# A change to a kernel

A Trainium2 kernel in Tile for eight cores. Each change is traced through the code before it is run; then its result is given, and at the end why.

## The inputs

From the reference program:

~~~python
D_MODEL = 1024
BATCH = 1
SEQ = 1024
DEPTH = 1
MIX_WIDTH = D_MODEL
POOL_WIDTH = MIX_WIDTH // 2
POOL_WINDOWS = (2, 4, 8, 16)
N_POOL_GROUPS = len(POOL_WINDOWS)
POOL_GROUP_WIDTH = POOL_WIDTH // N_POOL_GROUPS
ATTN_WIDTH = MIX_WIDTH - POOL_WIDTH
HEAD_DIM = 64
N_HEADS = ATTN_WIDTH // HEAD_DIM
IN_WIDTH = POOL_WIDTH + 3 * ATTN_WIDTH + N_HEADS
D_FF = 4 * D_MODEL
BLOCK_Q = 128
LN_EPS = 1e-5
NEG_INF = -1e30
ALPHA = float((2.0 * DEPTH) ** 0.25)
BETA = float((8.0 * DEPTH) ** -0.25)
kernel_name = "hybrid_pool_fox_postnorm_trunk"
_drawn_inputs = setup_float32
def setup_float32(seed: int = 0) -> dict:
    key = jax.random.key(0)
    ks = jax.random.split(key, 12)
    f32 = jnp.float32
    x = jax.random.normal(ks[0], (BATCH, SEQ, D_MODEL), f32)
    w_in = jax.random.normal(ks[1], (DEPTH, D_MODEL, IN_WIDTH), f32) * D_MODEL ** -0.5
    col_scale = np.ones((IN_WIDTH,), np.float32)
    col_scale[:POOL_WIDTH] = BETA
    col_scale[POOL_WIDTH + 2 * ATTN_WIDTH:POOL_WIDTH + 3 * ATTN_WIDTH] = BETA
    w_in = w_in * jnp.asarray(col_scale)
    b_f = 3.0 + 0.5 * jax.random.normal(ks[2], (DEPTH, N_HEADS), f32)
    pool_w = jax.random.normal(ks[3], (DEPTH, N_POOL_GROUPS, POOL_GROUP_WIDTH, POOL_GROUP_WIDTH), f32) * POOL_GROUP_WIDTH ** -0.5
    pool_scale = 1.0 + 0.1 * jax.random.normal(ks[4], (DEPTH, POOL_WIDTH), f32)
    w_out = jax.random.normal(ks[5], (DEPTH, MIX_WIDTH, D_MODEL), f32) * (MIX_WIDTH ** -0.5 * BETA)
    ln1_g = 1.0 + 0.05 * jax.random.normal(ks[6], (DEPTH, D_MODEL), f32)
    ln1_b = 0.02 * jax.random.normal(ks[7], (DEPTH, D_MODEL), f32)
    w_mlp1 = jax.random.normal(ks[8], (DEPTH, D_MODEL, D_FF), f32) * D_MODEL ** -0.5
    w_mlp2 = jax.random.normal(ks[9], (DEPTH, D_FF, D_MODEL), f32) * (D_FF ** -0.5 * BETA)
    ln2_g = 1.0 + 0.05 * jax.random.normal(ks[10], (DEPTH, D_MODEL), f32)
    ln2_b = 0.02 * jax.random.normal(ks[11], (DEPTH, D_MODEL), f32)
    return {"x": x, "w_in": w_in, "b_f": b_f, "pool_w": pool_w, "pool_scale": pool_scale,
            "w_out": w_out, "ln1_g": ln1_g, "ln1_b": ln1_b, "w_mlp1": w_mlp1,
            "w_mlp2": w_mlp2, "ln2_g": ln2_g, "ln2_b": ln2_b}
def setup_float32(seed=0):
    import zlib
    import numpy as np
    out = dict(_drawn_inputs(seed))
    spreads = {}
    factors = {'b_f': 32.216, 'pool_scale': 3.062, 'ln1_b': 2.752, 'ln2_b': 2.835}
    for name, (base, spread) in spreads.items():
        noise = np.random.default_rng([zlib.crc32(name.encode()), seed]).standard_normal(out[name].shape)
        drawn = base * np.exp(spread * noise) if base else spread * noise
        out[name] = __import__('jax').numpy.asarray(drawn.astype(out[name].dtype))
    for name, factor in factors.items():
        out[name] = (out[name] * factor).astype(out[name].dtype)
    return out
def setup_inputs():
    return {k: jnp.asarray(v).astype(jnp.bfloat16) for k, v in setup_float32(0).items()}
~~~

## The kernel

This version passes the check below.

~~~python
import concourse.bass as bass
import concourse.tile as tile
from concourse import mybir
ACT = mybir.ActivationFunctionType
ALU = mybir.AluOpType
AX = mybir.AxisListType
BF = mybir.dt.bfloat16
F32 = mybir.dt.float32
I32 = mybir.dt.int32
GROUP = [list(range(8))]
ALPHA = float(2.0 ** 0.25)
EPS = 1e-5
NEG = -1e30
ALL = ("core_a", "core_b", "hbm")
NC = 4
def input_shard_spec():
    return {
        "b_f": (None, ALL),
        "pool_w": (None, ("core_a", "core_b"), None, "hbm"),
        "pool_scale": (None, ALL),
        "w_out": (None, None, ALL),
        "ln1_g": (None, ALL),
        "ln1_b": (None, ALL),
        "w_mlp1": (None, None, ALL),
        "w_mlp2": (None, ALL, None),
    }
def kernel(tc, ins, outs):
    nc = tc.nc
    ds = bass.ds
    x = ins["x"][0]
    w_in, w_out = ins["w_in"][0], ins["w_out"][0]
    b_f, pool_w, pool_scale = ins["b_f"][0], ins["pool_w"][0], ins["pool_scale"][0]
    g1, b1, g2, b2 = (ins[k][0] for k in ("ln1_g", "ln1_b", "ln2_g", "ln2_b"))
    w1, w2 = ins["w_mlp1"][0], ins["w_mlp2"][0]
    out = outs[0][0]
    from contextlib import ExitStack
    es = ExitStack()
    sb = es.enter_context(tc.tile_pool(name="sb", bufs=1))
    pp = es.enter_context(tc.tile_pool(name="pp", bufs=2, space=bass.MemoryType.PSUM))
    nc.scalar.preload_act_table_set("natural_log_exp_and_others")
    E = mybir.EngineType
    es.enter_context(tc.manual_schedule(engines={E.PE, E.DVE, E.Activation, E.Pool}))
    wz = sb.tile([128, 512], BF, name="wz")
    nc.vector.memset(wz[:], 0.0)
    ident = sb.tile([128, 128], BF, name="ident")
    nc.gpsimd.memset(ident[:], 1.0)
    nc.gpsimd.affine_select(out=ident[:], in_=ident[:], compare_op=ALU.is_equal, fill=0.0, base=0, pattern=[[-1, 128]], channel_multiplier=1)
    xs = [sb.tile([128, 1024], BF, name=f"xs{i}") for i in range(8)]
    wqk = sb.tile([128, 8, 128], BF, name="wqk")
    wvf = sb.tile([128, 8, 65], BF, name="wvf")
    wu = sb.tile([128, 8, 128], BF, name="wu")
    pw = sb.tile([128, 64], BF, name="pw")
    bf_t = sb.tile([128, 1], BF, name="bf_t")
    cols = sb.tile([128, 3], BF, name="cols")
    wo = sb.tile([128, 8, 128], BF, name="wo")
    w1s = sb.tile([128, 8, 512], BF, name="w1s")
    w2s = sb.tile([128, 4, 1024], BF, name="w2s")
    gb2 = sb.tile([4, 2, 256], BF, name="gb2")
    win_v = w_in.rearrange("(c p) n -> p c n", p=128)
    vpid = nc.vector.partition_id()
    wtab = sb.tile([128, 4, 3], F32, name="wtab")
    for g in range(4):
        wn = 2 << g
        for i, val in enumerate((float(wn), 1.0 / wn, float(wn - 128))):
            nc.vector.memset(wtab[:, g, i:i + 1], val)
    wsel = sb.tile([128, 3], F32, name="wsel")
    nc.vector.tensor_copy(wsel[:].unsqueeze(1), wtab[:, ds(vpid // 2, 1), :])
    def ldx(i):
        nc.sync.dma_start(xs[i][:], x[128 * i:128 * i + 128, :])
    ldx(0)
    nc.sync.dma_start(bf_t[:], b_f.unsqueeze(0).to_broadcast([128, 1]))
    ldx(1)
    pid = nc.sync.partition_id()
    nc.sync.dma_start(wvf[:, :, 0:64], win_v[:, :, ds(pid * 64 + 1536, 64)])
    nc.sync.dma_start(wvf[:, :, 64:65], win_v[:, :, ds(pid + 2048, 1)])
    ldx(2)
    ldx(3)
    nc.sync.dma_start(wqk[:, :, 0:64], win_v[:, :, ds(pid * 64 + 512, 64)])
    nc.sync.dma_start(wqk[:, :, 64:128], win_v[:, :, ds(pid * 64 + 1024, 64)])
    ldx(4)
    ldx(5)
    nc.sync.dma_start(wu[:], win_v[:, :, ds((pid // 2) * 128, 128)])
    nc.sync.dma_start(pw[:], pool_w[0])
    ldx(6)
    ldx(7)
    nc.sync.dma_start(cols[0:64, 0:1], pool_scale.unsqueeze(1))
    nc.sync.dma_start(cols[:, 1:2], g1.unsqueeze(1))
    nc.sync.dma_start(cols[:, 2:3], b1.unsqueeze(1))
    nc.sync.dma_start(wo[0:64], w_out[0:512, :].rearrange("(h p) n -> p h n", p=64))
    nc.sync.dma_start(wo[64:128], w_out[512:1024, :].rearrange("(h p) n -> p h n", p=64))
    nc.sync.dma_start(w1s[:], w1.rearrange("(c p) n -> p c n", p=128))
    nc.sync.dma_start(w2s[:], w2.rearrange("(c p) n -> p c n", p=128))
    nc.sync.dma_start(gb2[:, 0, :], g2.rearrange("(b c) -> b c", b=4))
    nc.sync.dma_start(gb2[:, 1, :], b2.rearrange("(b c) -> b c", b=4))
    def psT(dt=BF):
        return pp.tile([128, 1024 if dt == BF else 512], dt, name="T")
    qT = sb.tile([128, 1024], BF, name="qT")
    kT = sb.tile([128, 1024], BF, name="kT")
    R = sb.tile([128, 8, 2, 64], BF, name="R")
    U = sb.tile([128, 8, 64], BF, name="U")
    tri = sb.tile([128, 128], F32, name="tri")
    onesf = sb.tile([128, 128], F32, name="onesf")
    mask12 = sb.tile([12, 4], BF, name="mask12")
    mneg = sb.tile([128, 128], BF, name="mneg")
    mnegT = sb.tile([128, 128], BF, name="mnegT")
    D0 = sb.tile([128, 128], BF, name="D0")
    D0f = sb.tile([128, 128], BF, name="D0f")
    D1 = sb.tile([128, 128], BF, name="D1")
    colf = sb.tile([128, 3], F32, name="colf")
    ssel = sb.tile([128, 2, 2], BF, name="ssel")
    csel = sb.tile([32, 2, 128], BF, name="csel")
    grpo = sb.tile([128, 128], F32, name="grpo")
    sel4 = sb.tile([4, 32, 4], BF, name="sel4")
    eps_t = sb.tile([128, 1], F32, name="eps_t")
    g_ = nc.gpsimd
    dif_i = sb.tile([128, 128], I32, name="dif_i")
    g_.iota(dif_i[:], pattern=[[1, 128]], base=0, channel_multiplier=-1)
    cnt_i = sb.tile([128, 128], I32, name="cnt_i")
    g_.iota(cnt_i[:], pattern=[[1, 128]], base=1, channel_multiplier=0)
    g_.memset(R[:, :, 0, :], 1.0)
    g_.memset(tri[:], 1.0)
    g_.affine_select(out=tri[:], in_=tri[:], compare_op=ALU.is_ge, fill=0.0, base=0, pattern=[[1, 128]], channel_multiplier=-1)
    g_.memset(onesf[:], 1.0)
    g_.memset(kT[64:96, :], 0.0)
    g_.memset(kT[96:97, :], 1.0)
    g_.memset(qT[64:96, :], 1.0)
    g_.memset(mneg[:], 0.0)
    g_.affine_select(out=mneg[:], in_=mneg[:], compare_op=ALU.is_ge, fill=NEG, base=0, pattern=[[-1, 128]], channel_multiplier=1)
    g_.memset(mnegT[:], 0.0)
    g_.affine_select(out=mnegT[:], in_=mnegT[:], compare_op=ALU.is_ge, fill=NEG, base=0, pattern=[[1, 128]], channel_multiplier=-1)
    g_.memset(ssel[:], 0.0)
    g_.memset(ssel[:, 0, 0:1], 1.0)
    g_.memset(ssel[:, 1, 1:2], 1.0)
    g_.memset(csel[:], 1.0 / 1024)
    g_.memset(eps_t[:], EPS)
    g_.memset(grpo[:], 0.25)
    gv = grpo[:].rearrange("p (x b) -> p x b", b=4)
    g_.affine_select(out=gv, in_=gv, compare_op=ALU.is_ge, fill=0.0, base=0, pattern=[[-4, 32], [0, 4]], channel_multiplier=1)
    g_.affine_select(out=gv, in_=gv, compare_op=ALU.is_ge, fill=0.0, base=3, pattern=[[4, 32], [0, 4]], channel_multiplier=-1)
    nc.vector.tensor_tensor(mask12[:], ident[0:12, 0:4], ident[0:12, 4:8], ALU.add)
    nc.vector.tensor_tensor(mask12[:], mask12[:], ident[0:12, 8:12], ALU.add)
    nc.vector.tensor_copy(sel4[:], ident[0:4, 0:4].unsqueeze(1).to_broadcast([4, 32, 4]))
    dif = sb.tile([128, 128], F32, name="dif")
    nc.gpsimd.tensor_copy(dif[:], dif_i[:])
    cnt = sb.tile([128, 128], F32, name="cnt")
    nc.gpsimd.tensor_copy(cnt[:], cnt_i[:])
    dt_ = sb.tile([128, 128], F32, name="dt_")
    dt2 = sb.tile([128, 128], F32, name="dt2")
    for p in range(2):
        par = ident[0:32, 0:32].rearrange("q (r p a) -> q p r a", p=2, a=2)[:, p]
        red = sb.tile([32, 1], F32, name=f"par{p}")
        nc.vector.tensor_reduce(red[:], par, AX.XY, ALU.add)
        g_.tensor_scalar(csel[:, p, :], csel[:, p, :], red[:], None, ALU.mult)
    def const_b():
        g_.tensor_scalar(cnt[:], cnt[:], wsel[:, 0:1], None, ALU.min)
        g_.tensor_scalar(dt_[:], dif[:], wsel[:, 0:1], None, ALU.is_lt)
        g_.tensor_scalar(D1[:], dif[:], wsel[:, 2:3], wsel[:, 1:2], ALU.is_lt, ALU.mult)
        g_.tensor_scalar(dif[:], dif[:], 0.0, None, ALU.is_ge)
        g_.tensor_tensor(dt_[:], dif[:], dt_[:], ALU.mult)
        g_.tensor_scalar(dif[:], dt_[:], wsel[:, 1:2], None, ALU.mult)
        g_.tensor_tensor(D0[:], dif[:], ident[:], ALU.subtract)
        nc.scalar.activation(cnt[:], cnt[:], ACT.Ln)
        nc.scalar.activation(cnt[:], cnt[:], ACT.Exp, scale=-1.0)
        g_.tensor_tensor(dt2[:], dt_[:], cnt[:], ALU.mult)
        g_.tensor_tensor(D0f[:], dt2[:], ident[:], ALU.subtract)
    def const_c():
        nc.vector.tensor_copy(colf[0:64, 0:1], cols[0:64, 0:1])
        nc.vector.tensor_copy(colf[:, 1:3], cols[:, 1:3])
    xT = sb.tile([128, 8, 1024], BF, name="xT")
    bff = sb.tile([128, 1], F32, name="bff")
    nc.scalar.copy(bff[:], bf_t[:])
    fcol = sb.tile([128, 8], F32, name="fcol")
    inc = sb.tile([128, 8], F32, name="inc")
    def tr(s):
        pT = psT()
        for c in range(8):
            nc.tensor.transpose(pT[:, 128 * c:128 * c + 128], xs[s][:, 128 * c:128 * c + 128], ident[:])
        trs[s] = pT
    trs = {}
    def trc(s, eng):
        src = trs[s][:].rearrange("p (c r) -> p c r", c=8)
        dst = xT[:, :, 128 * s:128 * s + 128]
        if eng:
            nc.scalar.copy(dst, src)
        else:
            nc.vector.tensor_copy(dst, src)
    def vf(s):
        pr = pp.tile([128, 65], F32, name="O")
        for c in range(8):
            nc.tensor.matmul(pr[:], lhsT=xT[:, c, 128 * s:128 * s + 128], rhs=wvf[:, c, :], start=(c == 0), stop=(c == 7))
        nc.scalar.activation(fcol[:, s:s + 1], pr[:, 64:65], ACT.Identity, bias=bff[:])
        nc.scalar.copy(R[:, s, 1, :], pr[:, 0:64])
    pqs = {}
    def qk_half(n, part):
        cs = slice(512 * n, 512 * n + 512)
        if part == 0:
            pqs[n] = pp.tile([128, 512], F32, name="M")
        pq = pqs[n]
        for c in range(4 * part, 4 * part + 4):
            nc.tensor.matmul(pq[:], lhsT=wqk[:, c, :], rhs=xT[:, c, cs], start=(c == 0), stop=(c == 7))
    def qk_copy(n):
        cs = slice(512 * n, 512 * n + 512)
        pq = pqs[n]
        nc.scalar.mul(qT[0:64, cs], pq[0:64, :], 0.125)
        nc.scalar.copy(kT[0:64, cs], pq[64:128, :])
    gst = {}
    def gate_a(n):
        hs = slice(4 * n, 4 * n + 4)
        f = fcol[:, hs]
        a = sb.tile([128, 4], F32, name=f"a{n}")
        nc.vector.scalar_tensor_tensor(a[:], f, -1.0, f, ALU.mult, ALU.max)
        e = sb.tile([128, 4], F32, name=f"e{n}")
        nc.scalar.activation(e[:], a[:], ACT.Exp, scale=-1.0)
        nc.scalar.activation(e[:], e[:], ACT.Ln, bias=1.0)
        gst[n] = e
    def gate_a2(n):
        hs = slice(4 * n, 4 * n + 4)
        f = fcol[:, hs]
        e = gst[n]
        ls = sb.tile([128, 4], F32, name=f"ls{n}")
        nc.vector.scalar_tensor_tensor(ls[:], f, 0.0, e[:], ALU.min, ALU.subtract)
        init = inc[:, 3:4] if n else 0.0
        nc.vector.tensor_tensor_scan(inc[:, hs], ls[:], ls[:], init, ALU.add, ALU.bypass)
        pref = sb.tile([128, 4], F32, name=f"pref{n}")
        nc.vector.tensor_tensor(pref[:], inc[:, hs], ls[:], ALU.subtract)
        gst[n] = (ls, pref)
    def gate_b(n):
        ls, pref = gst[n]
        pcf = pp.tile([128, 4], F32, name="O")
        nc.tensor.matmul(pcf[:], lhsT=tri[:], rhs=ls[:], start=True, stop=False)
        nc.tensor.matmul(pcf[:], lhsT=onesf[:], rhs=pref[:], start=False, stop=True)
        ncf = sb.tile([128, 4], F32, name=f"ncf{n}")
        nc.vector.tensor_scalar(ncf[:], pcf[:], -1.0, None, ALU.mult)
        c3 = sb.tile([128, 12], BF, name=f"c3{n}")
        r3 = sb.tile([128, 4], F32, name=f"r3{n}")
        nc.vector.tensor_copy(c3[:, 0:4], ncf[:])
        nc.vector.tensor_tensor(r3[:], ncf[:], c3[:, 0:4], ALU.subtract)
        nc.vector.tensor_copy(c3[:, 4:8], r3[:])
        nc.vector.tensor_tensor(c3[:, 8:12], r3[:], c3[:, 4:8], ALU.subtract)
        gst[n] = c3
    def gate_c(n):
        c3 = gst[n]
        pc3 = pp.tile([12, 128], BF, name="O")
        nc.tensor.transpose(pc3[:], c3[:], ident[:])
        nc.vector.tensor_tensor(
            kT[64:76, 512 * n:512 * n + 512].rearrange("p (b j) -> p b j", b=4),
            pc3[:].unsqueeze(1).to_broadcast([12, 4, 128]),
            mask12[:].unsqueeze(2).to_broadcast([12, 4, 128]),
            ALU.mult,
        )
    wuT = sb.tile([128, 1024], BF, name="wuT")
    wcu = sb.tile([128, 8, 64], BF, name="wcu")
    def pool_w_t():
        pT = psT()
        for c in range(8):
            nc.tensor.transpose(pT[:, 128 * c:128 * c + 128], wu[:, c, :], ident[:])
        nc.vector.tensor_copy(wuT[:], pT[:])
    def pool_w_m():
        pc = pp.tile([128, 8, 64], F32, name="M")
        for c in range(8):
            nc.tensor.matmul(pc[:, c, :], lhsT=wuT[:, 128 * c:128 * c + 128], rhs=pw[:], start=(c == 0), stop=(c == 7), skip_group_check=True)
        nc.scalar.copy(wcu[:], pc[:])
    def pool_proj(half):
        pu = pp.tile([128, 4, 64], F32, name="O")
        for i in range(4):
            s = 4 * half + i
            for c in range(8):
                nc.tensor.matmul(pu[:, i, :], lhsT=xT[:, c, 128 * s:128 * s + 128], rhs=wcu[:, c, :], start=(i == 0 and c == 0), stop=(i == 3 and c == 7), skip_group_check=True)
        nc.scalar.copy(U[:, 4 * half:4 * half + 4, :], pu[:])
    NSEM = 5 * NC
    mixT = [sb.tile([128, 256], BF, name=f"mixT{c}") for c in range(NC)]
    mixG = [sb.tile([128, 8, 256], BF, name=f"mixG{c}") for c in range(NC)]
    stS = [sb.tile([2, 2, 256], BF, name=f"stS{c}") for c in range(NC)]
    stG = [sb.tile([32, 256], BF, name=f"stG{c}") for c in range(NC)]
    x1S = [sb.tile([128, 256], BF, name=f"x1S{c}") for c in range(NC)]
    x1G = [sb.tile([128, 8, 256], BF, name=f"x1G{c}") for c in range(NC)]
    part = [[sb.tile([128, 1024], BF, name=f"xs{2 * c + j}") for j in range(2)] for c in range(NC)]
    zr = [sb.tile([128, 8, 256], BF, name=f"zr{c}") for c in range(NC)]
    oS = [sb.tile([128, 256], BF, name=f"oS{c}") for c in range(NC)]
    oG = [sb.tile([128, 8, 256], BF, name=f"oG{c}") for c in range(NC)]
    shared = mixG + stG + x1G + zr + oG
    xTs = sb.tile([128, 1024], BF, name="xTs")
    gbB = sb.tile([128, 2, 256], F32, name="gbB")
    with tc.collective(replica_groups=GROUP, shared_outs=[t[:] for t in shared], sems=NSEM) as cc:
        sems = [cc.sems[5 * c:5 * c + 5] for c in range(NC)]
        nmx, pts = {}, {}
        def s_blk(b):
            qs = slice(128 * b, 128 * b + 128)
            nk = 128 * (b + 1)
            nms = []
            for n0 in range(0, nk, 512):
                n1 = min(n0 + 512, nk)
                last = n1 == nk
                pS = pp.tile([128, 512], F32, name="T" if b >= 4 and n0 else "S")
                nc.tensor.matmul(pS[:, 0:n1 - n0], lhsT=qT[0:76, qs], rhs=kT[0:76, n0:n1], start=True, stop=not last)
                if last:
                    nc.tensor.matmul(pS[:, nk - 128 - n0:nk - n0], lhsT=ident[:], rhs=mneg[:], start=False, stop=True)
                nm = sb.tile([128, 1], F32 if nk > 512 else BF, name=f"nm{b}_{n0}")
                nc.vector.tensor_reduce(nm[:], pS[:, 0:n1 - n0], AX.X, ALU.max, negate=True)
                nms.append(nm)
            if len(nms) == 2:
                nm = sb.tile([128, 1], BF, name=f"nmc{b}")
                nc.vector.tensor_tensor(nm[:], nms[0][:], nms[1][:], ALU.min)
            nmx[b] = nm
        def nm_row(c):
            q0 = 256 * c
            pm = pp.tile([1, 256], F32, name="O")
            for j in range(2):
                nc.tensor.matmul(pm[:, 128 * j:128 * j + 128], lhsT=nmx[2 * c + j][:], rhs=ident[:], start=(j == 0), stop=(j == 1), skip_group_check=True)
            nc.scalar.copy(qT[96:97, q0:q0 + 256], pm[:])
        def st(c, k2):
            q0 = 256 * c
            nkb = 2 * c + 2
            if k2 == 0:
                pts[c] = sb.tile([128, 8, 256], BF, name="PT", bufs=2)
            PT = pts[c]
            pST = pp.tile([128, 2, 256], F32, name="S")
            for kb in (k2, k2 + 1):
                sl = slice(128 * kb, 128 * kb + 128)
                lastk = kb == nkb - 1
                qq = slice(q0 + 128, q0 + 256) if lastk else slice(q0, q0 + 256)
                dst = pST[:, 1, 0:128] if lastk else pST[:, kb - k2, :]
                nc.tensor.matmul(dst, lhsT=kT[0:97, sl], rhs=qT[0:97, qq], start=(kb == k2), stop=(kb == k2 + 1 and k2 + 2 < nkb), skip_group_check=True)
            if k2 + 2 == nkb:
                nc.tensor.matmul(pST[:, 0, 0:128], lhsT=ident[:], rhs=mnegT[:], start=False, stop=False, skip_group_check=True)
                nc.tensor.matmul(pST[:, 1, 0:128], lhsT=ident[:], rhs=mnegT[:], start=False, stop=True, skip_group_check=True)
                w = 384
            else:
                w = 512
            nc.scalar.activation(PT[:, k2:k2 + 2, :].rearrange("p a b -> p (a b)")[:, 0:w], pST[:].rearrange("p a b -> p (a b)")[:, 0:w], ACT.Exp)
        def pv(c):
            PT = pts[c]
            nkb = 2 * c + 2
            pO = pp.tile([128, 256], F32, name="O")
            for kb in range(nkb):
                lhsT = R[:, kb, :, :].rearrange("p a b -> p (a b)")
                if kb < nkb - 1:
                    nc.tensor.matmul(pO[:], lhsT=lhsT, rhs=PT[:, kb, :], start=(kb == 0), stop=False, skip_group_check=True)
                else:
                    nc.tensor.matmul(pO[:, 128:256], lhsT=lhsT, rhs=PT[:, kb, 0:128], start=False, stop=True, skip_group_check=True)
            rec = sb.tile([128, 256], F32, name="rec", bufs=4)
            nc.scalar.activation(rec[64:128, :], pO[0:64, :], ACT.Ln)
            nc.scalar.activation(rec[64:128, :], rec[64:128, :], ACT.Exp, scale=-1.0)
            pos[c] = (pO, rec)
        pos = {}
        def pv2(c):
            pO, rec = pos[c]
            nc.vector.tensor_tensor(mixT[c][64:128, :], pO[64:128, :], rec[64:128, :], ALU.mult)
        def pool_mix(c):
            pY = pp.tile([64, 256], F32, name="O")
            for j in range(2):
                b = 2 * c + j
                o_ = pY[:, 128 * j:128 * j + 128]
                nc.tensor.matmul(o_, lhsT=U[:, b, :], rhs=(D0f if b == 0 else D0)[:], start=(j == 0), stop=False, skip_group_check=True)
                if b:
                    nc.tensor.matmul(o_, lhsT=U[:, b - 1, :], rhs=D1[:], start=False, stop=(j == 1), skip_group_check=True)
            nc.vector.tensor_scalar(mixT[c][0:64, :], pY[:], colf[0:64, 0:1], None, ALU.mult)
        def send_mix(c):
            i = cc.remote_dma_broadcast_einops(mixG[c][:], mixT[c][:], remote_sem=sems[c][0], repeat="R p f -> S p R f")
            cc.wait_inc(sems[c][0], i, acquire=[mixG[c][:]])
        ys = {}
        def w_stage(c):
            pW = pp.tile([128, 256], F32, name="M")
            for h in range(8):
                nc.tensor.matmul(pW[:], lhsT=wo[:, h, :], rhs=mixG[c][:, h, :], start=(h == 0), stop=(h == 7))
            y = sb.tile([128, 256], F32, name="y", bufs=4)
            nc.vector.scalar_tensor_tensor(y[:], xTs[:, 256 * c:256 * c + 256], ALPHA, pW[:], ALU.mult, ALU.add)
            yb = sb.tile([128, 256], BF, name="yb", bufs=4)
            nc.vector.tensor_copy(yb[:], y[:])
            yq = sb.tile([128, 256], BF, name="yq", bufs=4)
            nc.scalar.activation(yq[:], y[:], ACT.Square)
            ys[c] = (y, yb, yq)
        def w_stat(c):
            y, yb, yq = ys[c]
            ps = pp.tile([2, 256], F32, name="M")
            nc.tensor.matmul(ps[:], lhsT=ssel[:, 0, :], rhs=yb[:], start=True, stop=False)
            nc.tensor.matmul(ps[:], lhsT=ssel[:, 1, :], rhs=yq[:], start=False, stop=True)
            nc.vector.tensor_copy(stS[c][:, 0, :], ps[:])
            nc.vector.tensor_tensor(stS[c][:, 1, :], ps[:], stS[c][:, 0, :], ALU.subtract)
            i = cc.remote_dma_broadcast_einops(stG[c][:], stS[c][:], remote_sem=sems[c][1], repeat="R p a f -> S (R p a) f")
            cc.wait_inc(sems[c][1], i, acquire=[stG[c][:]])
        def ln1_stage(c):
            y = ys[c][0]
            pm0 = pp.tile([128, 256], F32, name="M")
            nc.tensor.matmul(pm0[:], lhsT=csel[:, 0, :], rhs=stG[c][:], start=True, stop=True)
            pm1 = pp.tile([128, 256], F32, name="M")
            nc.tensor.matmul(pm1[:], lhsT=csel[:, 1, :], rhs=stG[c][:], start=True, stop=True)
            mu2 = sb.tile([128, 256], F32, name="mu2", bufs=2)
            nc.scalar.activation(mu2[:], pm0[:], ACT.Square)
            t = sb.tile([128, 256], F32, name="t", bufs=4)
            nc.vector.tensor_tensor(t[:], y[:], pm0[:], ALU.subtract)
            var = sb.tile([128, 256], F32, name="var", bufs=4)
            nc.vector.tensor_tensor(var[:], pm1[:], mu2[:], ALU.subtract)
            nc.vector.tensor_scalar(var[:], var[:], 0.0, None, ALU.max)
            nc.scalar.activation(var[:], var[:], ACT.Ln, bias=eps_t[:])
            nc.scalar.activation(var[:], var[:], ACT.Exp, scale=-0.5)
            l1[c] = (t, var)
        l1 = {}
        def ln1_b(c):
            t, var = l1[c]
            nc.vector.tensor_tensor(t[:], t[:], var[:], ALU.mult)
            nc.vector.tensor_scalar(x1S[c][:], t[:], colf[:, 1:2], colf[:, 2:3], ALU.mult, ALU.add)
            i = cc.remote_dma_broadcast_einops(x1G[c][:], x1S[c][:], remote_sem=sems[c][2], repeat="R p f -> S p R f")
            cc.wait_inc(sems[c][2], i, acquire=[x1G[c][:]])
        xrow = {}
        def resid(c):
            pT = pp.tile([128, 2, 128], BF, name="T")
            xr = sb.tile([128, 2, 128], BF, name="xr", bufs=4)
            for j in range(2):
                nc.tensor.transpose(pT[:, j, :], x1S[c][:, 128 * j:128 * j + 128], ident[:])
            nc.scalar.mul(xr[:], pT[:], ALPHA)
            xrow[c] = xr
        hts = {}
        def mlp1(c, f2):
            if f2 == 0:
                hts[c] = sb.tile([128, 4, 256], BF, name="hT", bufs=2)
            hT = hts[c]
            pH = pp.tile([128, 2, 256], F32, name="S")
            for i in range(2):
                f = 2 * f2 + i
                for k in range(8):
                    nc.tensor.matmul(pH[:, i, :], lhsT=w1s[:, k, 128 * f:128 * f + 128], rhs=x1G[c][:, k, :], start=(i == 0 and k == 0), stop=(i == 1 and k == 7), skip_group_check=True)
            rl = sb.tile([128, 2, 256], BF, name="rl", bufs=2)
            nc.scalar.activation(rl[:], pH[:], ACT.Relu)
            rls[c, f2] = rl
        rls = {}
        def sq(c, f2):
            rl, hT = rls[c, f2], hts[c]
            nc.vector.tensor_tensor(hT[:, 2 * f2:2 * f2 + 2, :], rl[:], rl[:], ALU.mult)
        def mlp2(c, j):
            hT = hts[c]
            for n in range(2):
                pz = pp.tile([128, 512], F32, name="T")
                for f in range(4):
                    nc.tensor.matmul(pz[:], lhsT=hT[:, f, 128 * j:128 * j + 128], rhs=w2s[:, f, 512 * n:512 * n + 512], start=(f == 0), stop=(f == 3))
                if n:
                    nc.scalar.copy(part[c][j][:, 512:1024], pz[:])
                else:
                    nc.vector.tensor_copy(part[c][j][:, 0:512], pz[:])
            pd = part[c][j][:].rearrange("p (s q) -> p s q", s=8)[:, ds(vpid, 1), :]
            nc.vector.tensor_tensor(pd, pd, xrow[c][:, j:j + 1, :], ALU.add)
            rs_tot[c] = rs_tot.get(c, 0) + cc.remote_dma_broadcast_einops(
                zr[c][64 * j:64 * j + 64, :, :], part[c][j][:].rearrange("p (b q) -> p b q", b=4), remote_sem=sems[c][3],
                rearrange="R (S a) b c -> S (a b) R c")
            if j:
                cc.wait_inc(sems[c][3], rs_tot[c], acquire=[zr[c][:]])
        rs_tot = {}
        def mlp(c):
            mlp1(c, 0)
            mlp1(c, 1)
            mlp2(c, 0)
            mlp2(c, 1)
        l2 = {}
        def ln2_a(c):
            pz = pp.tile([128, 256], F32, name="O")
            for r in range(8):
                nc.tensor.matmul(pz[:], lhsT=ident[:], rhs=zr[c][:, r, :], start=(r == 0), stop=(r == 7))
            st = sb.tile([128, 6], F32, name="st", bufs=2)
            nc.vector.bn_stats(st[:], pz[:])
            mv = sb.tile([128, 2], F32, name="mv", bufs=2)
            l2[c] = (pz, mv)
            nc.vector.bn_aggr(mv[:], st[:])
            nc.vector.scalar_tensor_tensor(mv[:, 1:2], mv[:, 0:1], mv[:, 0:1], mv[:, 1:2], ALU.mult, ALU.add)
        def ln2_b(c):
            pz, mv = l2[c]
            pg = pp.tile([128, 2], F32, name="O")
            nc.tensor.matmul(pg[:], lhsT=grpo[:], rhs=mv[:], start=True, stop=True)
            mg = sb.tile([128, 2], F32, name="mg", bufs=2)
            nc.vector.tensor_copy(mg[:], pg[:])
            m2 = sb.tile([128, 1], F32, name="m2", bufs=2)
            nc.vector.tensor_tensor(m2[:], mg[:, 0:1], mg[:, 0:1], ALU.mult)
            nc.vector.tensor_scalar(m2[:], mg[:, 1:2], m2[:], 0.0, ALU.subtract, ALU.max)
            nc.scalar.activation(m2[:], m2[:], ACT.Ln, bias=eps_t[:])
            nc.scalar.activation(m2[:], m2[:], ACT.Exp, scale=-0.5)
            o1 = sb.tile([128, 256], F32, name="o1", bufs=2)
            nc.vector.scalar_tensor_tensor(o1[:], pz[:], mg[:, 0:1], gbB[:, 0, :], ALU.subtract, ALU.mult)
            l2[c] = (o1, m2)
        def ln2_c(c):
            o1, m2 = l2[c]
            nc.vector.scalar_tensor_tensor(oS[c][:], o1[:], m2[:], gbB[:, 1, :], ALU.mult, ALU.add)
            i = cc.remote_dma_broadcast_einops(oG[c][:], oS[c][:], remote_sem=sems[c][4], repeat="R p f -> S p R f")
            cc.wait_inc(sems[c][4], i, acquire=[oG[c][:]])
            for j in range(2):
                r0 = 256 * c + 128 * j
                dst = out[r0:r0 + 128, :].rearrange("(S a) (b q) -> (a b) S q", S=8, b=4)
                nc.sync.dma_start(dst, oG[c][64 * j:64 * j + 64, :, :])
        pw0 = pp.tile([128, 512], F32, name="S")
        for i in range(7):
            nc.tensor.matmul(pw0[:], lhsT=wz[:, 0:128], rhs=wz[:], start=(i == 0), stop=(i == 6))
        tr(0)
        trc(0, 0)
        tr(1)
        trc(1, 0)
        vf(0)
        vf(1)
        tr(2)
        trc(2, 0)
        tr(3)
        trc(3, 0)
        vf(2)
        vf(3)
        gate_a(0)
        const_b()
        qk_half(0, 0)
        tr(4)
        gate_a2(0)
        trc(4, 0)
        gate_b(0)
        qk_half(0, 1)
        tr(5)
        trc(5, 1)
        gate_c(0)
        qk_copy(0)
        vf(4)
        pool_w_t()
        s_blk(0)
        s_blk(1)
        tr(6)
        s_blk(2)
        s_blk(3)
        trc(6, 0)
        vf(5)
        tr(7)
        trc(7, 0)
        nm_row(0)
        pool_w_m()
        nm_row(1)
        vf(6)
        st(0, 0)
        vf(7)
        st(1, 0)
        gate_a(1)
        st(1, 2)
        pv(0)
        pool_proj(0)
        gate_a2(1)
        pv2(0)
        qk_half(1, 0)
        pv(1)
        gate_b(1)
        const_c()
        pool_mix(0)
        send_mix(0)
        pv2(1)
        qk_half(1, 1)
        pool_mix(1)
        send_mix(1)
        gate_c(1)
        qk_copy(1)
        nc.vector.tensor_copy(xTs[:].unsqueeze(1), xT[:, ds(vpid, 1), :])
        pool_proj(1)
        s_blk(4)
        s_blk(5)
        w_stage(0)
        s_blk(6)
        nm_row(2)
        s_blk(7)
        w_stat(0)
        st(2, 0)
        st(2, 2)
        w_stage(1)
        nm_row(3)
        st(2, 4)
        w_stat(1)
        st(3, 0)
        pv(2)
        st(3, 2)
        ln1_stage(0)
        st(3, 4)
        pv2(2)
        pool_mix(2)
        send_mix(2)
        st(3, 6)
        ln1_b(0)
        pv(3)
        pv2(3)
        pool_mix(3)
        send_mix(3)
        ln1_stage(1)
        ln1_b(1)
        w_stage(2)
        w_stat(2)
        resid(0)
        mlp1(0, 0)
        w_stage(3)
        sq(0, 0)
        mlp1(0, 1)
        w_stat(3)
        ln1_stage(2)
        sq(0, 1)
        ln1_b(2)
        mlp2(0, 0)
        ln1_stage(3)
        ln1_b(3)
        mlp2(0, 1)
        pgb = pp.tile([128, 2, 256], F32, name="M")
        nc.tensor.matmul(pgb[:].rearrange("p a b -> p (a b)"), lhsT=sel4[:].rearrange("p a b -> p (a b)"), rhs=gb2[:].rearrange("p a b -> p (a b)"), start=True, stop=True)
        nc.scalar.copy(gbB[:], pgb[:])
        mlp1(1, 0)
        sq(1, 0)
        resid(1)
        mlp1(1, 1)
        sq(1, 1)
        ln2_a(0)
        mlp2(1, 0)
        ln2_b(0)
        ln2_c(0)
        mlp2(1, 1)
        resid(2)
        mlp1(2, 0)
        sq(2, 0)
        mlp1(2, 1)
        sq(2, 1)
        ln2_a(1)
        mlp2(2, 0)
        ln2_b(1)
        ln2_c(1)
        mlp2(2, 1)
        resid(3)
        mlp1(3, 0)
        sq(3, 0)
        mlp1(3, 1)
        sq(3, 1)
        ln2_a(2)
        mlp2(3, 0)
        ln2_b(2)
        ln2_c(2)
        mlp2(3, 1)
        ln2_a(3)
        ln2_b(3)
        ln2_c(3)
    es.close()
~~~

## The check

Each version is built for the chip and then run in the instruction-level simulator with its race detector on. The run must end, and the outputs must be finite and agree with the reference within bounds. A version can fail by a data race, a semaphore race, a deadlock, NaN or inf, wrong values, a read of memory that it has not written, or a refusal by the build. The simulator fills memory that was never written with NaN and refuses most reads of bytes that still belong to an earlier tile. Tile gives a tile its slot at its first write; tiles of one tag take their slots in the order in which the code first writes them, while other ready work may be reordered; a deadlock over slots is found when the kernel is built.

## Change 1, to the kernel above

~~~diff
--- before.py
+++ after.py
@@ -226,7 +226,7 @@
         gst[n] = (ls, pref)
     def gate_b(n):
         ls, pref = gst[n]
-        pcf = pp.tile([128, 4], F32, name="O")
+        pcf = pp.tile([128, 4], F32, name="M")
         nc.tensor.matmul(pcf[:], lhsT=tri[:], rhs=ls[:], start=True, stop=False)
         nc.tensor.matmul(pcf[:], lhsT=onesf[:], rhs=pref[:], start=False, stop=True)
         ncf = sb.tile([128, 4], F32, name=f"ncf{n}")
@@ -240,7 +240,7 @@
         gst[n] = c3
     def gate_c(n):
         c3 = gst[n]
-        pc3 = pp.tile([12, 128], BF, name="O")
+        pc3 = pp.tile([12, 128], BF, name="M")
         nc.tensor.transpose(pc3[:], c3[:], ident[:])
         nc.vector.tensor_tensor(
             kT[64:76, 512 * n:512 * n + 512].rearrange("p (b j) -> p b j", b=4),
@@ -261,7 +261,7 @@
             nc.tensor.matmul(pc[:, c, :], lhsT=wuT[:, 128 * c:128 * c + 128], rhs=pw[:], start=(c == 0), stop=(c == 7), skip_group_check=True)
         nc.scalar.copy(wcu[:], pc[:])
     def pool_proj(half):
-        pu = pp.tile([128, 4, 64], F32, name="O")
+        pu = pp.tile([128, 4, 64], F32, name="T")
         for i in range(4):
             s = 4 * half + i
             for c in range(8):
@@ -404,7 +404,7 @@
             cc.wait_inc(sems[c][2], i, acquire=[x1G[c][:]])
         xrow = {}
         def resid(c):
-            pT = pp.tile([128, 2, 128], BF, name="T")
+            pT = pp.tile([128, 2, 128], BF, name="M")
             xr = sb.tile([128, 2, 128], BF, name="xr", bufs=4)
             for j in range(2):
                 nc.tensor.transpose(pT[:, j, :], x1S[c][:, 128 * j:128 * j + 128], ident[:])
@@ -413,14 +413,14 @@
         hts = {}
         def mlp1(c, f2):
             if f2 == 0:
-                hts[c] = sb.tile([128, 4, 256], BF, name="hT", bufs=2)
+                hts[c] = sb.tile([128, 4, 256], BF, name="hT", bufs=3)
             hT = hts[c]
             pH = pp.tile([128, 2, 256], F32, name="S")
             for i in range(2):
                 f = 2 * f2 + i
                 for k in range(8):
                     nc.tensor.matmul(pH[:, i, :], lhsT=w1s[:, k, 128 * f:128 * f + 128], rhs=x1G[c][:, k, :], start=(i == 0 and k == 0), stop=(i == 1 and k == 7), skip_group_check=True)
-            rl = sb.tile([128, 2, 256], BF, name="rl", bufs=2)
+            rl = sb.tile([128, 2, 256], BF, name="rl", bufs=4)
             nc.scalar.activation(rl[:], pH[:], ACT.Relu)
             rls[c, f2] = rl
         rls = {}
@@ -452,9 +452,16 @@
             mlp2(c, 1)
         l2 = {}
         def ln2_a(c):
-            pz = pp.tile([128, 256], F32, name="O")
-            for r in range(8):
-                nc.tensor.matmul(pz[:], lhsT=ident[:], rhs=zr[c][:, r, :], start=(r == 0), stop=(r == 7))
+            if c == NC - 1:
+                pz = pp.tile([128, 256], F32, name="O")
+                for r in range(8):
+                    nc.tensor.matmul(pz[:], lhsT=ident[:], rhs=zr[c][:, r, :], start=(r == 0), stop=(r == 7))
+            else:
+                z4 = sb.tile([128, 4, 256], F32, name="z4")
+                nc.vector.tensor_tensor(z4[:], zr[c][:, 0:4, :], zr[c][:, 4:8, :], ALU.add)
+                nc.vector.tensor_tensor(z4[:, 0:2, :], z4[:, 0:2, :], z4[:, 2:4, :], ALU.add)
+                pz = sb.tile([128, 256], F32, name="pz", bufs=2)
+                nc.vector.tensor_tensor(pz[:], z4[:, 0, :], z4[:, 1, :], ALU.add)
             st = sb.tile([128, 6], F32, name="st", bufs=2)
             nc.vector.bn_stats(st[:], pz[:])
             mv = sb.tile([128, 2], F32, name="mv", bufs=2)
@@ -508,43 +515,43 @@
         gate_b(0)
         qk_half(0, 1)
         tr(5)
-        trc(5, 1)
         gate_c(0)
         qk_copy(0)
+        trc(5, 0)
         vf(4)
-        pool_w_t()
+        tr(6)
         s_blk(0)
         s_blk(1)
-        tr(6)
+        pool_w_t()
         s_blk(2)
+        trc(6, 0)
+        nm_row(0)
         s_blk(3)
-        trc(6, 0)
         vf(5)
         tr(7)
         trc(7, 0)
-        nm_row(0)
+        st(0, 0)
+        nm_row(1)
         pool_w_m()
-        nm_row(1)
         vf(6)
-        st(0, 0)
+        st(1, 0)
+        pv(0)
         vf(7)
-        st(1, 0)
         gate_a(1)
         st(1, 2)
-        pv(0)
         pool_proj(0)
+        const_c()
+        pv2(0)
         gate_a2(1)
-        pv2(0)
         qk_half(1, 0)
-        pv(1)
-        gate_b(1)
-        const_c()
         pool_mix(0)
         send_mix(0)
+        pv(1)
+        pool_mix(1)
+        gate_b(1)
         pv2(1)
+        send_mix(1)
         qk_half(1, 1)
-        pool_mix(1)
-        send_mix(1)
         gate_c(1)
         qk_copy(1)
         nc.vector.tensor_copy(xTs[:].unsqueeze(1), xT[:, ds(vpid, 1), :])
@@ -552,80 +559,80 @@
         s_blk(4)
         s_blk(5)
         w_stage(0)
+        nm_row(2)
         s_blk(6)
-        nm_row(2)
+        w_stat(0)
+        w_stage(1)
+        st(2, 0)
         s_blk(7)
-        w_stat(0)
-        st(2, 0)
+        w_stat(1)
         st(2, 2)
-        w_stage(1)
+        st(2, 4)
         nm_row(3)
-        st(2, 4)
-        w_stat(1)
+        ln1_stage(0)
         st(3, 0)
         pv(2)
+        ln1_b(0)
+        ln1_stage(1)
         st(3, 2)
-        ln1_stage(0)
-        st(3, 4)
         pv2(2)
         pool_mix(2)
         send_mix(2)
+        ln1_b(1)
+        st(3, 4)
         st(3, 6)
-        ln1_b(0)
         pv(3)
         pv2(3)
         pool_mix(3)
         send_mix(3)
-        ln1_stage(1)
-        ln1_b(1)
+        resid(0)
+        resid(1)
+        mlp1(0, 0)
+        sq(0, 0)
         w_stage(2)
+        mlp1(0, 1)
+        sq(0, 1)
         w_stat(2)
-        resid(0)
-        mlp1(0, 0)
         w_stage(3)
-        sq(0, 0)
-        mlp1(0, 1)
+        mlp1(1, 0)
+        sq(1, 0)
         w_stat(3)
         ln1_stage(2)
-        sq(0, 1)
+        mlp2(0, 0)
         ln1_b(2)
-        mlp2(0, 0)
+        mlp2(0, 1)
         ln1_stage(3)
+        mlp1(1, 1)
+        sq(1, 1)
         ln1_b(3)
-        mlp2(0, 1)
         pgb = pp.tile([128, 2, 256], F32, name="M")
         nc.tensor.matmul(pgb[:].rearrange("p a b -> p (a b)"), lhsT=sel4[:].rearrange("p a b -> p (a b)"), rhs=gb2[:].rearrange("p a b -> p (a b)"), start=True, stop=True)
         nc.scalar.copy(gbB[:], pgb[:])
-        mlp1(1, 0)
-        sq(1, 0)
-        resid(1)
-        mlp1(1, 1)
-        sq(1, 1)
+        resid(2)
+        resid(3)
+        mlp1(2, 0)
+        sq(2, 0)
+        mlp2(1, 0)
+        mlp2(1, 1)
         ln2_a(0)
-        mlp2(1, 0)
+        mlp1(2, 1)
+        sq(2, 1)
+        mlp1(3, 0)
+        sq(3, 0)
         ln2_b(0)
         ln2_c(0)
-        mlp2(1, 1)
-        resid(2)
-        mlp1(2, 0)
-        sq(2, 0)
-        mlp1(2, 1)
-        sq(2, 1)
+        mlp1(3, 1)
+        sq(3, 1)
+        mlp2(2, 0)
+        mlp2(2, 1)
         ln2_a(1)
-        mlp2(2, 0)
         ln2_b(1)
         ln2_c(1)
-        mlp2(2, 1)
-        resid(3)
-        mlp1(3, 0)
-        sq(3, 0)
-        mlp1(3, 1)
-        sq(3, 1)
+        mlp2(3, 0)
+        mlp2(3, 1)
         ln2_a(2)
-        mlp2(3, 0)
         ln2_b(2)
         ln2_c(2)
-        mlp2(3, 1)
         ln2_a(3)
         ln2_b(3)
         ln2_c(3)
~~~

### Trace

1. Hunks in order.
 - `gate_b`: `pcf` moves from PSUM tag O to M.
 - `gate_c`: `pc3` moves from O to M.
 - `pool_proj`: `pu` moves from O to T.
 - `resid`: `pT` moves from T to M.
 - `mlp1`: `hT` goes from 2 to 3 slots, `rl` from 2 to 4.
 - `ln2_a`: chunks 0 to 2 sum `zr` on VectorE through new SBUF tiles `z4` (1 slot) and `pz` (2 slots). Chunk 3 keeps the PE sum in tag O.
 - Call order, first part: `trc(5)` moves to VectorE, and `pool_w_t`, `nm_row`, `st`, `pv`, `const_c`, `pool_mix` and `gate_b(1)` move.
 - Call order, second part: `w_*`, `ln1_*`, `resid`, `mlp1/2` and `ln2_*` move.

2. PSUM count. Tags T, O, M and S have two slots of one bank each, eight banks in all. The largest tile, 512 F32 or 1024 BF, is 2048 bytes, so retagging changes no size. The `[12,128]` BF and `[128,2,128]` BF transposes fit a bank.

3. Tag M around the first gate. `qk_half(0, 0)` takes one slot for `pqs[0]`, which lives until `qk_copy(0)`. `gate_b(0)` takes the second, released by `ncf = -pcf`. Can `gate_c(0)` get a slot for `pc3` while `pqs[0]` is live? The `pcf` slot is free after the VectorE read. Were the other slot meant instead, its release is the two ScalarE copies of `qk_copy(0)`, which need `qk_half(0, 1)`, earlier on PE, and nothing from `gate_c`. No cycle. `pool_w_m` follows with both released.

4. Second gate. `gate_a2(1)`, then `qk_half(1, 0)` (slot 1), then `gate_b(1)` (slot 2, freed at `ncf1`), `qk_half(1, 1)`, `gate_c(1)`, `qk_copy(1)`: the same pattern. `gate_a(1)` stands after `vf(7)`, so `fcol[:, 4:8]` is complete. `kT[64:76, 512:]` is written before `s_blk(4)`.

5. Tag T. `tr(5)` and `tr(6)` hold both slots when `pool_w_t` is reached? `trc(5, 0)` stands before `tr(6)`, so `tr(4)` and `tr(5)` are both read by then. `pool_w_t` takes the slot beside `tr(6)`. `tr(7)` follows `trc(6, 0)`. `pool_proj(0)` finds `trc(7, 0)` and the `wuT` copy already issued. `pool_proj(1)`, the second halves of `s_blk(4..7)` and `mlp2` each read their tile directly after writing it.

6. Tag O from `vf(6)`: `pv(0)`, `vf(7)`, `pool_mix(0)`, `pv(1)`, `pool_mix(1)`, `nm_row(2)`. `pO(0)` is held to `pv2(0)`, which precedes `pool_mix(0)`; `vf(7)` uses the other slot and ScalarE empties it. `pO(1)` is held while `pool_mix(1)` takes the slot emptied by `pool_mix(0)`'s `tensor_scalar`. `pv2(1)` comes before `nm_row(2)`. Later, `pv(2)` to `pv2(2)` has no O tile between, and `pv(3)` is alike. At the end `ln2_a(3)` holds one slot and `pg` takes the other. This tag always finds a release issued earlier.

7. Reads against writers in the attention part. `nm_row(0)` follows `s_blk(0)` and `s_blk(1)`; `nm_row(1)` follows `s_blk(3)`. `st(0, 0)` follows `nm_row(0)`; `st(1, 0)` follows `nm_row(1)`. `nm_row(2)` follows `s_blk(5)`, and `nm_row(3)` follows `s_blk(7)`. `pv(0)` needs `R` blocks 0 and 1, `pv(1)` blocks 0 to 3, all written. `PT` has two slots: `st(2, 0)` needs `pv(0)`, `st(3, 0)` needs `pv(1)`; both precede.

8. `pool_mix(0)` reads `U` (from `pool_proj(0)`), `D0f` (`const_b`) and `colf` (`const_c`, now just before `pv2(0)`). `pool_proj(0)` reads `wcu`, from `pool_w_m` before `vf(6)`. `pool_mix(1)` reads `U` blocks 1 to 3, in the first half. `const_c` earlier on VectorE only waits longer for the `cols` DMAs, which depend on no VectorE work.

9. LayerNorm 1. `w_stage(0)` and `w_stage(1)` follow both `send_mix` calls and the `xTs` copy. M runs `pW`, `ps`, `pW`, `ps`, then `pm0` and `pm1` together; every earlier tile is read inside its own function, so both slots come free. Is any M tile held across `ln1_stage(1)`, `(2)` or `(3)`? `pm0` and `pm1` are read within their own call, and `pgb` is copied at once. `resid(0)` and `resid(1)` follow `ln1_b(1)`; `resid(2)` and `resid(3)` follow `ln1_b(3)`. `xr`, `t`, `var` and `y` have four slots for four chunks.

10. Exchanges. Every core runs the same order, and each consumer stands after its own core's corresponding send. Chunk c keeps its five semaphores; `rs_tot` still adds j=0 and j=1 before the wait on `sems[c][3]`. `ln1_b(2)` between `mlp2(0, 0)` and `mlp2(0, 1)` uses `sems[2][2]`, a different one. No semaphore gets another increment source.

11. MLP. `mlp2(0, 0)` follows `sq(0, 1)`; `mlp2(1, 0)` follows `sq(1, 1)`; chunks 2 and 3 likewise. `hT` is first written by `sq(c, 0)`; chunk 3 reuses chunk 0's slot after `mlp2(0, 1)`. `rl` is consumed by the next `sq`, before its slot comes round. `mlp1(1, 0)` follows `ln1_b(1)`, `mlp1(2, 0)` follows `ln1_b(2)`, and `mlp1(3, 0)` follows `ln1_b(3)`.

12. New `ln2_a`. `zr[c]` is BF `[128,8,256]`; halves `[128,4,256]` add into F32 `z4`. The in-place `z4[:, 0:2]` add names identical output and first-input positions, so no element is read after being replaced. All operands start at partition 0, avoiding the two-quadrant hazard that the Trainium skill's vector page warns of. `pz` is written over 256 columns before `bn_stats`; `ln2_b` reads it as an ordinary SBUF operand. Does VectorE read `zr` before arrival? `cc.wait_inc(sems[c][3], rs_tot[c], acquire=[zr[c][:]])` is issued in `mlp2(c, 1)`, ahead of `ln2_a(c)` for 0, 1 and 2. That acquire names the tile, not PE. `gbB` is written before `ln2_b(0)`.

13. SBUF bytes per partition, tiles rounded to 32.
 - Weights, `xs`, `wtab` and `wsel`: 42560.
 - From `qT` to `par1`: 14016, giving 56576.
 - `xT`, `bff`, `fcol`, `inc`, `wuT`, `wcu`, gate tiles: 20000, giving 76576.
 - `mixT`, `mixG`, `stS`, `stG`, `x1S`, `x1G`, `zr`, `oS`, `oG`, `xTs`, `gbB`: 81920, giving 158496 (`part` shares the `xs` tags).
 - `nm` tiles 512, `PT` 8192, `rec` 4096, `y/yb/yq` 8192, `mu2` 2048, `t/var` 8192, `xr` 2048: giving 191776.
 - `hT` 6144, `rl` 4096, `z4` 4096, `pz` 2048, `o1` 2048, small statistics 256: giving 210464.
 
 The Trainium skill's SBUF page leaves about 208 KiB. Spare is about 2,400: tight, but inside. Any reserve by the collective helper is not printed.

14. Weighing. No tag needs a slot whose release depends on a later step of the waiting engine, every moved read has its writer ahead of it, and the sums keep F32. The riskiest new access is VectorE's read of `zr`, closed by the `acquire=[zr[c][:]]` wait; the remaining doubt is the narrow SBUF margin. The forecast is a pass.

Verdict before the run: it passes the check (chance of passing: 80 in 100).

### Result

The version passed the check.

## Why change 1 passed

A near version read memory that it had not written, or went out of bounds:

~~~text
concourse.bass_interp.WorkerFailure: Worker process crashed during simulation: 1 (exit code 1), 2 (exit code 1), 3 (exit code 1), 4 (exit code 1), 5 (exit code 1), 6 (exit code 1), 7 (exit code 1), 8 (exit code 1)
Worker 1 raised RuntimeError: Attempt to read data for sbuf tensor colf_181 (id: 40) accessed memory that's uninitialized
(The other workers' errors are in this exception's `raised`, and on stderr.)
~~~

From that version to this one:

~~~diff
--- before.py
+++ after.py
@@ -541,4 +541,5 @@
         st(1, 2)
         pool_proj(0)
+        const_c()
         pv2(0)
         gate_a2(1)
@@ -552,5 +553,4 @@
         send_mix(1)
         qk_half(1, 1)
-        const_c()
         gate_c(1)
         qk_copy(1)
~~~

The easiest place to break is the constant tile `colf`. `pool_mix` reads it in `nc.vector.tensor_scalar(mixT[c][0:64, :], pY[:], colf[0:64, 0:1], None, ALU.mult)`, while only `const_c` fills it, by `nc.vector.tensor_copy(colf[0:64, 0:1], cols[0:64, 0:1])` and the copy of columns 1 to 2. The change reorders both calls. It puts `const_c()` after `pool_proj(0)` and before `pv2(0)`, so it still stands ahead of `pool_mix(0)` and `pool_mix(1)`.

The near version called `const_c()` only after `qk_half(1, 1)`, behind both `pool_mix` calls. Its message says that a read of `colf_181` met uninitialized memory. The reader is likely `pool_mix(0)`, the first in the code; the message does not name it.

The rule comes from the code and the message: a read is tied to writes traced before it, and a later write gives it nothing to wait for. In the kernel before the change the same protection was `const_c()` directly before `pool_mix(0)`.

The other new access, VectorE's sum over `zr`, stays behind `cc.wait_inc(sems[c][3], rs_tot[c], acquire=[zr[c][:]])`. That announcement stops no engine; it makes this core's later reads of `zr[c]` wait for the count, whichever engine makes them.

On a chip. No chip run of this version is shown, and a pass in the simulator leaves that open.

The trace in hindsight. The forecast was right. Step 8 decided it: it names `colf`, its writer `const_c` and the place "now just before `pv2(0)`", which precedes `pool_mix(0)`. Step 14 put the `zr` read first instead; step 12 had closed it correctly.

The sum in step 13 recounts: 42560, 14016, 20000, 81920, 33280 and 18688 make 210464, leaving about 2,400 of about 212,800. That step left the collective helper's possible reserve open as unprinted; the pass settles that this build found room. It also settles, for this build, that the retagged PSUM tiles cause no slot deadlock.

To carry over. When a change reorders calls of helper functions, check for each shared constant tile, such as `colf`, that the call that fills it still stands before the first call that reads it.
